# A change to a kernel

A Trainium2 kernel in raw Bass. Each change is traced through the code before it is run; then its result is given, and at the end why.

## The inputs

From the reference program:

~~~python
D_MODEL = 1024
BATCH = 1
SEQ = 512
DEPTH = 1
HG_HEADS = 8
HG_DK = 128
HG_DV = D_MODEL // HG_HEADS
HG_CHUNK = 64
RET_HEADS = 8
RET_DV = D_MODEL // RET_HEADS
RET_DK = RET_DV // 2
RET_CHUNK = 128
ROPE_BASE = 10000.0
EPS = 1e-6
HG_Q = HG_HEADS * HG_DK
HG_V = HG_HEADS * HG_DV
RET_Q = RET_HEADS * RET_DK
RET_V = RET_HEADS * RET_DV
SPLITS = [HG_Q, HG_Q, HG_V, HG_V, RET_Q, RET_Q, RET_V, RET_V, D_MODEL, D_MODEL]
D_IN = sum(SPLITS)
DEPTH_2 = 2
N_A_LAYERS = DEPTH_2 // 2
N_B_LAYERS = DEPTH_2 - N_A_LAYERS
CONV_WIDTH = 31
HEAD_DIM = 64
N_HEADS = D_MODEL // HEAD_DIM
N_KV_HEADS = N_HEADS // 4
GROUP = N_HEADS // N_KV_HEADS
WINDOW = 128
BLOCK = 128
N_BUCKETS = 32
MAX_DISTANCE = 128
D_FF = -(-8 * D_MODEL // (3 * 256)) * 256
NEG_INF = -1e30
_drawn_inputs = setup_inputs
def setup_inputs(seed=0):
    out = dict(first_inputs(seed))
    for name, value in second_inputs(seed + 1).items():
        if name != "x":
            out[name + "_2"] = value
    return out
def setup_inputs(seed=0):
    import zlib
    import numpy as np
    out = dict(_drawn_inputs(seed))
    spreads = {}
    factors = {'norm_g': 3.268,
     'b_ada': 3.12,
     'hg_lb_logits': 7.003,
     'hg_norm_g': 8.0,
     'ret_norm_g': 8.0,
     'conv_b_pw1_2': 3.627,
     'conv_ln_b_2': 3.868,
     'norm_kv_2': 4.274,
     'sinks_2': 8.0}
    for name, (base, spread) in spreads.items():
        noise = np.random.default_rng([zlib.crc32(name.encode()), seed]).standard_normal(out[name].shape)
        drawn = base * np.exp(spread * noise) if base else spread * noise
        out[name] = __import__('jax').numpy.asarray(drawn.astype(out[name].dtype))
    for name, factor in factors.items():
        out[name] = (out[name] * factor).astype(out[name].dtype)
    return out
~~~

## The kernel

This version passes the check below. Parts that the changes do not touch are left out, as marked.

~~~python
from contextlib import ExitStack
import numpy as np
import concourse.bass as bass
from concourse import mybir
F32 = mybir.dt.float32
F32R = mybir.dt.float32r
I32 = mybir.dt.int32
ACT = mybir.ActivationFunctionType
ALU = mybir.AluOpType
AX_X = mybir.AxisListType.X
P = 128
T = 512
D = 1024
KC = D // P
# ... lines 15 to 22 left out
ROT_HALF = RET_DK // 2
TAPS = 31
# ... lines 25 to 27 left out
AH = 16
KVH = 4
HD = 64
BAND = 256
REACH = 383
NEG = -1e30
ADA_CHUNKS = 2 * KC
# ... lines 35 to 47 left out
        for part, n in enumerate(FF_PARTS):
# ... lines 49 to 55 left out
START, QUADS = phase_starts()
VEC = {}
# ... lines 58 to 62 left out
    VEC[_name] = _at
    _at += _n
VECS = _at
# ... lines 66 to 69 left out
LAST_LOW = 2
class Steps:
    def __init__(self, eng, sem):
        self.eng, self.sem = eng, sem
        self.base, self.local, self.i, self.per = 0, 0, None, 0
    def enter(self, i, per):
        self.base, self.local, self.i, self.per = self.base + self.local, 0, i, per
    def leave(self, trips):
        assert self.local == self.per, (self.local, self.per)
        self.base, self.local, self.i, self.per = self.base + trips * self.per, 0, None, 0
    def mark(self, ins):
        ins.then_inc(self.sem, 1)
        self.local += 1
        return self.local
    def wait(self, local=None):
        v = self.base + (self.local if local is None else local)
        self.eng.wait_ge(self.sem, v if self.i is None else self.i * self.per + v)
    def done(self, ins):
        self.mark(ins)
        self.wait()
def program(nc, weights, ada_in, c_in, xT, vec_in, sinks_in, rel_in, ret_tab, lvl_in, eye_in, tri_in, hot_in, ident_in,
            rel_scratch, outT):
    ctx = ExitStack()
    with ctx:
        def sb(name, shape, dt=F32, where=ctx):
            return where.enter_context(nc.sbuf_tensor(name, shape, dt))
        def sem(name):
            return ctx.enter_context(nc.semaphore(name))
# ... lines 98 to 105 left out
        x0 = sb("x0", [P, KC, T], where=xa_mem)
        xa_mem.close()
        xa_hi = sb("xa_hi", [P, KC, T], F32R)
        xa_lo = sb("xa_lo", [P, KC, T], F32R)
        vec = sb("vec", [P, VECS])
        ones = sb("ones", [P, P])
        ident = sb("ident", [P, P])
# ... lines 113 to 118 stand in the diff
        rstd = sb("rstd", [P, T])
        hbuf = sb("hbuf", [P, 4, T])
        sink = sb("sink", [P, AH])
        sink_neg = sb("sink_neg", [P, AH])
        row_min = sb("row_min", [P, 2, NT])
        row_all = sb("row_all", [P, 2, NT])
        row_sum = sb("row_sum", [P, 2, NT])
# ... lines 126 to 134 left out
        mix_gain = sb("mix_gain", [P, KC], where=first)
# ... lines 136 to 138 left out
        ada_w = sb("ada_w", [P, ADA_CHUNKS, D], where=ada_mem)
        c_wide = sb("c_wide", [P, 2, D], where=ada_mem)
# ... lines 141 to 166 left out
        bias = sb("bias", [P, AH, BAND], where=second)
# ... lines 168 to 183 left out
        qT = sb("qT", [P, 2, T], where=attn_mem)
        scores = sb("scores", [P, 2, NT, BAND], where=attn_mem)
        pT = sb("pT", [P, 2, 2 * NT - 1, P], where=attn_mem)
        attn_mem.close()
        end_mem = ExitStack()
        y = sb("y", [P, KC, T], where=end_mem)
        end_mem.close()
# ... lines 191 to 196 stand in the diff
        tile_done = [sem(f"tile_done{j}") for j in range(SLOTS)]
        evicted = [sem(f"evicted{j}") for j in range(SLOTS)]
        bank_full = [sem(f"bank_full{b}") for b in range(4)]
        taken = [sem(f"taken{b}") for b in range(4)]
        act_own = sem("act_own")
        dve_own = sem("dve_own")
        consts_in = sem("consts_in")
        vec_loaded = sem("vec_loaded")
        c_loaded = sem("c_loaded")
        ada_loaded = [sem(f"ada_loaded{n}") for n in range(KC)]
        c_wide_ready = sem("c_wide_ready")
        x_in = [sem(f"x_in{n}") for n in range(2)]
        tabs_in = sem("tabs_in")
        res_in = sem("res_in")
        hot_in_sem = sem("hot_in_sem")
# ... lines 212 to 218 stand in the diff
        second_ready = sem("second_ready")
        both_ready = sem("both_ready")
        sum_done = sem("sum_done")
        rstd_ready = sem("rstd_ready")
        h_ready = sem("h_ready")
        xh_ready = sem("xh_ready")
        x_ready = sem("x_ready")
# ... lines 226 to 272 left out
        def vcol(name, c=0):
            return vec[:, VEC[name] + c:VEC[name] + c + 1]
        def vdyn(name, c):
            return vec[:, bass.ds(c + VEC[name], 1)]
# ... lines 277 to 292 left out
        X_MIX, X_CONV_IN, X_PW2, X_FF0, X_KV, X_Q, X_FF1 = range(7)
        U_LV = (0, 15)
        U_SC = (7, 22)
        U_AV = ((11, 12), (26, 27))
        U_NORM = ((13, 14), (28, 29))
        USES = (8, 8, 7, 7)
        block = ctx.enter_context(nc.Block())
        @block.sync
        def _(sp):
# ... lines 302 to 315 stand in the diff
            sp.dma_start(eye_mask[:], eye_in).then_inc(consts_in, 16)
            sp.dma_start(tri[:], tri_in).then_inc(consts_in, 16)
            sp.dma_start(sink[:], sinks_in.to_broadcast([P, AH])).then_inc(consts_in, 16)
            with sp.Fori(1, QUADS) as i:
                for j in range(SLOTS):
                    sp.wait_ge(lo_ready[j], i + 1)
                    load(i, j)
            for c in range(KC):
                sp.wait_ge(y_ready, c + 1)
                sp.dma_start(outT[c * P:(c + 1) * P, :], y[:, c, :]).then_inc(out_done, 16)
            sp.wait_ge(out_done, 16 * KC)
        @block.gpsimd
        def _(pool):
            TT = nc.gpsimd.tensor_tensor
            for j in range(SLOTS):
                pool.sem_inc(lo_ready[j], 1)
# ... lines 332 to 342 stand in the diff
                        w_low(p * (PAIR_CHUNKS // SLOTS) + (START["pairs"] + c // SLOTS), c % SLOTS)
            for c in range(FIRST_LOW):
                pool.wait_ge(m_hi, c + 1)
                TT(xa_lo[:, c, :], mixed[:, c, :], xa_hi[:, c, :].bitcast(F32), ALU.subtract).then_inc(m_lo, 1)
            w_low(START["w_out"], 3)
            with pool.Fori(START["w_out"] + 1, START["pw1"]) as i:
                for j in range(SLOTS):
                    w_low(i, j)
            for j in range(3):
                w_low(START["pw1"], j)
            def low(m):
                pool.wait_ge(glu_high, m + 1)
                TT(glu_lo[:, m % 2, :], glu[:, DVE_CONV + m, :], glu_hi[:, m % 2, :].bitcast(F32), ALU.subtract)\
                    .then_inc(glu_low, 1)
            pool.wait_ge(both_ready, 1)
            w_low(START["pw1"], 3)
            with pool.Fori(START["pw1"] + 1, START["pw2"]) as i:
                for j in range(SLOTS):
                    w_low(i, j)
            low(0)
            w_low(START["pw2"], 0)
            w_low(START["pw2"], 1)
            low(1)
            w_low(START["pw2"], 2)
            low(2)
            total = hbuf[:, 3, :]
            for n, c in enumerate(range(1, KC - 1)):
# ... lines 370 to 375 left out
                TT(total, conv[:, 0, :] if n == 0 else total, conv[:, c, :], ALU.add).then_inc(conv_sum, 1)
            w_low(START["pw2"], 3)
            with pool.Fori(START["pw2"] + 1, QUADS) as i:
                for j in range(SLOTS):
                    w_low(i, j)
        @block.scalar
        def _(act):
            own = Steps(act, act_own)
            def w_high(I, j):
                act.wait_ge(raw_in[j], I * 16 + 16)
                act.wait_ge(tile_done[j], I + 1)
                nc.scalar.copy(w_hi[:, j, :], w_raw[:, j, :]).then_inc(hi_ready[j], 1)
            def ahead(I, j):
                if not isinstance(I, int) or I * SLOTS + j + 3 < QUADS * SLOTS:
                    w_high(I + (j + 3) // SLOTS, (j + 3) % SLOTS)
            def full(I, j):
                act.wait_ge(tile_done[j], I + 2)
                return gps[:, j, :]
# ... lines 394 to 396 left out
                if c >= 2:
                    act.wait_ge(sum_done, SUMS[n] - KC + c - 1)
                nc.scalar.activation(sq[:, c % 2, :], src, ACT.Square).then_inc(sq_ready, 1)
            def rms_finish(n):
                act.wait_ge(sum_done, SUMS[n])
                own.done(nc.scalar.activation(lnv[:], aps[:, 0, :], ACT.Ln, bias=eps_col[:], scale=1.0 / D))
# ... lines 403 to 416 stand in the diff
            act.wait_ge(made, 1)
            rms_finish(RMS_MIX)
# ... lines 419 to 429 stand in the diff
                def chunk(c):
                    ahead(at(c), c % SLOTS)
                    return full(at(c), c % SLOTS)
                def bank(u):
                    act.wait_ge(bank_full[u % 4], p * USES[u % 4] + (u // 4 + 1))
                    return aps[:, u % 4, :]
                def decays(e):
                    act.wait_ge(exps_ready, p * 2 + (e + 1))
                    nc.scalar.activation(kt[:], kt[:], ACT.Exp)
                    nc.scalar.activation(hbuf[:, 0, :], hbuf[:, 0, :], ACT.Exp)
                    nc.scalar.activation(hbuf[:, 1, :], cum[:, e, :], ACT.Exp).then_inc(decay_ready, 1)
                def far_scores(e):
                    u = U_LV[e] + 5
                    nc.scalar.copy(at_h[:, P:T], bank(u)[:, 0:3 * P]).then_inc(taken[u % 4], 1)
                    b = bank(u + 1)
                    nc.scalar.copy(at_h[:, T + 2 * P:2 * T], b[:, 0:2 * P])
                    nc.scalar.copy(at_h[:, 2 * T + 3 * P:3 * T], b[:, 2 * P:3 * P]).then_inc(taken[(u + 1) % 4], 1)
                def head_square(e, r):
                    nc.scalar.activation(hbuf[:, 2 + r, :], bank(U_AV[e][r]), ACT.Square).then_inc(osq_ready, 1)
                def head_rstd(e):
# ... lines 450 to 456 left out
                    for r, dst in enumerate((lnv, rstd)):
                        u = U_NORM[e][r]
                        act.wait_ge(taken[u % 4], p * USES[u % 4] + (u // 4 + 2))
                        nc.scalar.activation(dst[:], dst[:], ACT.Exp, scale=-0.5).then_inc(hnorm, 1)
                for e in range(2):
                    nc.scalar.activation(forget[:, e, :], chunk(e), ACT.Sigmoid).then_inc(evicted[e], 1)
                act.wait_ge(gates_used, p * 4 + 1)
                for e in range(2):
                    nc.scalar.activation(sq[:, e, :], chunk(2 + e), ACT.Sigmoid).then_inc(q_sig, 1)
# ... lines 466 to 480 left out
                for n in range(2):
                    b = full(at(6 + n), 2 + n)
                    nc.scalar.copy(rqk[:, n, :], b)
                    for r in range(0, P, ROT_HALF):
                        o = r ^ ROT_HALF
                        last = nc.scalar.copy(unit[o:o + ROT_HALF, n, :], b[r:r + ROT_HALF, :])
                    last.then_inc(evicted[2 + n], 1)
# ... lines 488 to 494 left out
                def gate_product(c, e, first):
                    b = chunk(c) if c < PAIR_CHUNKS - 1 else full(at(c), c % SLOTS)
                    if first:
# ... lines 498 to 500 left out
                        nc.scalar.activation(sq[:, e, :], b, ACT.Sigmoid).then_inc(gate_sig, 1)
                    else:
                        act.wait_ge(evicted[(c - 2) % SLOTS], at(c - 2) + 2)
                        nc.scalar.activation(sq[:, e, :], b, ACT.Sigmoid).then_inc(evicted[c % SLOTS], 1)
# ... lines 505 to 523 left out
            act.dma_start(res[:], xT.rearrange("(k p) t -> p k t", p=P)).then_inc(res_in, 16)
            for c in range(KC):
                if c in (0, KC - 1):
                    act.wait_ge(mixed_ready, 2 * PAIRS + (0 if c == 0 else 1))
                nc.scalar.copy(xa_hi[:, c, :], mixed[:, c, :]).then_inc(m_hi, 1)
# ... lines 529 to 531 left out
            nc.scalar.copy(tap_hi[:], taps[:, :, DVE_CONV:]).then_inc(taps_high, 1)
# ... lines 533 to 549 left out
            nc.scalar.activation(sq[:, 0, :], lnv[:], ACT.Exp, scale=-1.0).then_inc(rstd_ready, 1)
# ... lines 551 to 553 left out
            nc.scalar.activation(sq[:, 0, :], lnv[:], ACT.Exp, scale=-0.5).then_inc(second_ready, 1)
            act.wait_ge(rel_copied, 2)
            act.dma_start(rel_scratch, rel_rows[:, None, :].to_broadcast([AH, P, REACH + 1])).then_inc(rel_out, 16)
            def diagonals(m, groups):
                hi, lo = ((diag_hi, diag_lo), (turn_hi, turn_lo))[m % 2]
                for g in groups:
                    for k in range(g * TAP_GROUP, min((g + 1) * TAP_GROUP, TAPS)):
                        nc.scalar.mul(hi[:, k, :], ident[:], tap_hi[:, k, m:m + 1].bitcast(F32))
                        last = nc.scalar.mul(lo[:, k, :], ident[:], tap_lo[:, k, m:m + 1].bitcast(F32))
                    last.then_inc(diag_ready, 1)
            def split_high(m):
                c = DVE_CONV + m
                act.wait_ge(evicted[2 * (c % 2)], START["pw1"] + c // 2 + 2)
                nc.scalar.copy(glu_hi[:, m % 2, :], glu[:, c, :]).then_inc(glu_high, 1)
            nc.scalar.preload_act_table(ACT.Sigmoid)
            act.wait_ge(taps_ready, 1)
            for c in range(KC):
# ... lines 571 to 576 left out
                nc.scalar.activation(conv[:, c, :], conv[:, c, :], ACT.Sigmoid, bias=vcol("b_pw1", c + KC)).then_inc(sig_ready, 1)
                if c == DVE_CONV:
                    act.wait_ge(rel_out, 16)
                    band = bass.AP(rel_scratch.tensor, P - 1, [[REACH, P], [P * (REACH + 1), AH], [1, BAND]])
                    act.dma_start(bias[:], band).then_inc(bias_in, 16)
# ... lines 582 to 600 left out
            for c in range(KC):
                act.wait_ge(h_ready, KC + c + 1)
                nc.scalar.activation(conv[:, c, :], hbuf[:, c % 4, :], ACT.Silu, bias=vcol("ln_b", c))
                nc.scalar.activation(xa_hi[:, c, :], hbuf[:, c % 4, :], ACT.Silu, bias=vcol("ln_b", c))\
                  .then_inc(xh_ready, 1)
# ... lines 606 to 608 left out
            def ffn(layer, hidden, n_next, gain=None, dst=None):
                for part, n in enumerate(FF_PARTS):
                    f0 = layer * FF_CHUNKS + sum(FF_PARTS[:part])
                    with act.Fori(0, n // 2) as i:
                        I = i + START[f"up{layer}{part}"]
                        for m in range(2):
# ... lines 615 to 619 left out
                            nc.scalar.copy(hidden[:, bass.ds(i * 2 + m, 1), :], hbuf[:, 2 * m:2 * m + 1, :]).then_inc(ff_hi, 1)
# ... lines 621 to 626 left out
            I = START["kv"]
# ... lines 628 to 650 left out
            def attention_high(c):
                act.wait_ge(o_full, c + 1)
                nc.scalar.copy(xb_hi[:, c, :], gps[:, c % SLOTS, :]).then_inc(o_hi, 1)
            def attention_exp(c):
                for e in range(2):
                    hh = 2 * c + e
                    for n in range(NT):
                        s = scores[:, e, n, P if n == 0 else 0:BAND]
                        act.wait_ge(min_ready, NT * hh + n + 1)
                        nc.scalar.activation(s, s, ACT.Exp, bias=row_min[:, e, n:n + 1], scale=-1.0,
                                             accum_out=row_sum[:, e, n:n + 1])
# ... lines 662 to 677 left out
        def _(dve):
            own = Steps(dve, dve_own)
            TT, TS, STT = nc.vector.tensor_tensor, nc.vector.tensor_scalar, nc.vector.scalar_tensor_tensor
# ... lines 681 to 690 left out
            def x_build(src, gain, hi, lo):
                dve.wait_ge(rstd_ready, RMS_LN + 1)
                def h(c):
                    STT(hbuf[:, c % 4, :], src[:, c, :], gain(c), rstd[:], ALU.mult, ALU.mult).then_inc(h_ready, 1)
                for c in range(3):
                    h(c)
                for c in range(KC):
                    dve.wait_ge(xh_ready, KC * X_PW2 + c + 1)
                    TT(lo[:, c, :], src[:, c, :], hi[:, c, :].bitcast(F32), ALU.subtract).then_inc(x_ready, 1)
                    if c + 3 < KC:
                        h(c + 3)
            def gain_low(b, c, gain, hi, lo):
                dve.wait_ge(xh_ready, KC * b + c + 1)
                STT(lo[:, c, :], res[:, c, :], gain(c), hi[:, c, :].bitcast(F32), ALU.mult, ALU.subtract).then_inc(x_ready, 1)
            nc.vector.memset(ones[:], 1.0)
            nc.vector.memset(eps_col[:], EPS).then_inc(made, 1)
            own.done(nc.vector.memset(reset[:], 1.0))
            own.done(nc.vector.memset(reset[:, :].rearrange("p (t s) -> p t s", s=P)[:, :, 0:1], 0.0))
            own.done(nc.vector.memset(at_h[:], 0.0))
            dve.wait_ge(vec_loaded, 16)
            l0, l1 = (vec[:, VEC[n]:VEC[n] + KC] for n in ("lb0", "lb1"))
            own.done(TT(lbt[:, 2, :], l0, l1, ALU.max))
            TT(lbt[:, 0, :], l0, lbt[:, 2, :], ALU.subtract)
# ... lines 714 to 747 stand in the diff
            own.done(nc.vector.reciprocal(lbt[:, 1, :], lbt[:, 0, :]))
            own.done(TT(lower[:], lbt[:, 2, :], lbt[:, 1, :], ALU.mult))
            own.done(TS(one_minus[:], lower[:], -1.0, 1.0, ALU.mult, ALU.add))
            with dve.Fori(0, PAIRS) as p:
                own.enter(p, PAIR_STEPS)
                def at(c):
                    return p * (PAIR_CHUNKS // SLOTS) + (START["pairs"] + c // SLOTS)
                def chunk(c):
                    return full(at(c), c % SLOTS)
                def was_evicted(c):
                    dve.wait_ge(evicted[c % SLOTS], at(c) + 2)
                def bank(u):
                    dve.wait_ge(bank_full[u % 4], p * USES[u % 4] + (u // 4 + 1))
                    return aps[:, u % 4, :]
                def was_taken(u):
                    dve.wait_ge(taken[u % 4], p * USES[u % 4] + (u // 4 + 2))
                def exponents(e):
                    x = cum[:, e, :]
                    for level in range(LEVELS):
                        left, right, mid = halves(x, level)
                        to_left, to_right, _ = halves(kt[:, level, :], level)
                        TT(to_left, mid, left, ALU.subtract)
                        TT(to_right, right, mid, ALU.subtract)
                    tiles = x.rearrange("p (t s) -> p t s", s=P)
                    TT(hbuf[:, 0, :].rearrange("p (t s) -> p t s", s=P),
                       tiles[:, :, P - 1:P].to_broadcast([P, NT, P]), tiles, ALU.subtract).then_inc(exps_ready, 1)
                def decayed(e):
# ... lines 775 to 784 left out
                    own.wait()
# ... lines 786 to 823 left out
                def normalize(e, r, dst):
                    u = U_AV[e][r]
                    dve.wait_ge(hnorm, p * 4 + (2 * e + r + 1))
                    TT(dst, aps[:, u % 4, :], (lnv, rstd)[r][:], ALU.mult).then_inc(taken[u % 4], 1)
# ... lines 828 to 840 left out
                own.wait()
                own.done(TS(key[:], forget[:], -1.0, 1.0, ALU.mult, ALU.add))
                TS(forget[:], forget[:], TINY, None, ALU.max).then_inc(f_ready, 1)
                for e in range(2):
                    dve.wait_ge(q_sig, p * 2 + (e + 1))
                    TT(q[:, e, :], gps[:, 2 + e, :], sq[:, e, :], ALU.mult).then_inc(evicted[2 + e], 1)
# ... lines 847 to 849 left out
                own.wait()
                exponents(0)
                for e in range(2):
                    c = GATE_CHUNKS[e]
                    dve.wait_ge(raw_in[c % SLOTS], at(c) * 16 + 16)
                    own.done(nc.vector.tensor_tensor_reduce(
                        hbuf[:, 2:4, :].rearrange("p e t -> p (e t)"), w_raw[:, c % SLOTS, :], silu_c, op0=ALU.mult, op1=ALU.add,
                        scale=1.0, scalar=0.0, accum_out=gate_sum[:, e:e + 1]))
# ... lines 858 to 869 left out
                for n in range(2):
# ... lines 871 to 873 left out
                    TT(rqk[:, n, :], rqk[:, n, :], unit[:, n, :], ALU.add).then_inc(rot_ready, 1)
# ... lines 875 to 899 left out
                TT(mixed[:, bass.ds(p * 2, 1), :], gates[:, 0:1, :], gates[:, 2:3, :], ALU.add).then_inc(mixed_ready, 1)
# ... lines 901 to 907 left out
                TT(mixed[:, bass.ds(p * 2 + 1, 1), :], gates[:, 1:2, :], gates[:, 3:4, :], ALU.add).then_inc(mixed_ready, 1)
                own.leave(PAIRS)
            dve.wait_ge(m_lo, FIRST_LOW)
            for c in range(FIRST_LOW, KC):
                dve.wait_ge(m_hi, c + 1)
                dve.wait_ge(mixed_ready, 2 * PAIRS + 1)
                TT(xa_lo[:, c, :], mixed[:, c, :], xa_hi[:, c, :].bitcast(F32), ALU.subtract).then_inc(m_lo, 1)
# ... lines 915 to 918 left out
            TT(tap_lo[:], taps[:, :, DVE_CONV:], tap_hi[:].bitcast(F32), ALU.subtract).then_inc(taps_ready, 1)
# ... lines 920 to 987 left out
            def gate(c, I, j, scaled_at):
                dve.wait_ge(sig_ready, c + 1)
                own.wait(scaled_at)
                STT(glu[:, c, PAD:], gps[:, j, :], vcol("b_pw1", c), conv[:, c, :], ALU.add, ALU.mult).then_inc(evicted[j], 1)
# ... lines 992 to 1004 left out
            for c in range(KC):
                STT(conv[:, c, :], aps[:, 1, :], -1.0 / D, conv[:, c, :], ALU.mult, ALU.add).then_inc(center_done, 1)
            dve.wait_ge(center_done, KC)
            dve.wait_ge(x_ready, KC * X_PW2)
# ... lines 1009 to 1011 left out
            def ffn(layer, hidden_hi, hidden_lo, norm, n_next, build=None):
                dve.wait_ge(rstd_ready, norm + 1)
                for part, n in enumerate(FF_PARTS):
                    f0 = layer * FF_CHUNKS + sum(FF_PARTS[:part])
                    with dve.Fori(0, n // 2) as i:
                        I = i + START[f"up{layer}{part}"]
                        for m in range(2):
# ... lines 1019 to 1026 left out
                            TT(hidden_lo[:, bass.ds(i * 2 + m, 1), :], hbuf[:, 2 * m:2 * m + 1, :],
                               hidden_hi[:, bass.ds(i * 2 + m, 1), :].bitcast(F32), ALU.subtract).then_inc(ff_lo, 1)
                    if part < len(FF_PARTS) - 1:
                        with dve.Fori(0, KC // SLOTS) as i:
                            for j in range(SLOTS):
                                r = res[:, bass.ds(i * SLOTS + j, 1), :]
                                full(i + START[f"down{layer}{part}"], j)
                                TT(r, gps[:, j:j + 1, :], r, ALU.add).then_inc(evicted[j], 1)
# ... lines 1035 to 1046 left out
            def attention_min(c):
                for e in range(2):
                    hh = 2 * c + e
                    dve.wait_ge(s_full, hh + 1)
                    for n in range(NT):
                        k = slice(P if n == 0 else 0, BAND)
                        o = (n % 2) * BAND
                        nc.vector.tensor_tensor_reduce(
                            scores[:, e, n, k], aps[:, 2 * e + n // 2, o + k.start:o + k.stop], bias[:, hh, k],
                            op0=ALU.add, op1=ALU.min, scale=1.0, scalar=sink_neg[:, hh:hh + 1],
                            accum_out=row_min[:, e, n:n + 1]).then_inc(min_ready, 1)
# ... lines 1058 to 1066 left out
            def attention_low(c):
                dve.wait_ge(o_hi, c + 1)
                TT(xb_lo[:, c, :], gps[:, c % SLOTS, :], xb_hi[:, c, :].bitcast(F32), ALU.subtract).then_inc(o_lo, 1)
# ... lines 1070 to 1083 left out
            for c in range(KC):
                STT(y[:, c, :], res[:, c, :], vcol("norm_final", c), rstd[:], ALU.mult, ALU.mult).then_inc(y_ready, 1)
        @block.tensor
        def _(pe):
            mm = nc.tensor.matmul
# ... lines 1089 to 1093 left out
            def dense(I, j, x, blocks=KC, operand=None, part=None):
                k0, k1 = part or (0, blocks)
                if k0 == 0:
                    ready(I, j)
                for k in range(k0, k1):
                    if operand is not None:
                        operand(k)
                    w = slice(k * P, (k + 1) * P)
                    mm(gps[:, j, :], w_hi[:, j, w], x[0][:, k, :], start=k == 0, stop=False)
                    mm(gps[:, j, :], w_hi[:, j, w], x[1][:, k, :], start=False, stop=False)
                    last = mm(gps[:, j, :], w_lo[:, j, w], x[0][:, k, :], start=False, stop=k == blocks - 1)
                if k1 == blocks:
                    last.then_inc(tile_done[j], 1)
            def dense_behind(I, j, x, high, low):
# ... lines 1108 to 1113 left out
                for k in range(KC):
                    low(k)
                    last = mm(gps[:, j, :], w_hi[:, j, k * P:(k + 1) * P], x[1][:, k, :], start=False, stop=k == KC - 1)
                last.then_inc(tile_done[j], 1)
            def dense_tokens(I, j, x):
                ready(I, j)
                ready(I, j + 1)
                for t in range(NT):
                    tok = slice(t * P, (t + 1) * P)
                    out = gps[:, j + t // 2, 2 * (t % 2) * P:2 * (t % 2 + 1) * P]
                    for k in range(KC):
                        w = slice(k * P, (k + 1) * P)
                        wh, wl = w_hi[:, j:j + 2, w], w_lo[:, j:j + 2, w]
                        mm(out, x[0][:, k, tok], wh, start=k == 0, stop=False)
                        mm(out, x[1][:, k, tok], wh, start=False, stop=False)
                        last = mm(out, x[0][:, k, tok], wl, start=False, stop=k == KC - 1)
                last.then_inc(tile_done[j + 1], 1)
            def sum_squares(n, c):
                pe.wait_ge(sq_ready, KC * n + c + 1)
                mm(aps[:, 0, :], ones[:], sq[:, c % 2, :], start=c == 0, stop=c == KC - 1).then_inc(sum_done, 1)
            def sum_running(n, double=False, columns=False):
                pe.wait_ge(sq_used, USED[n] + KC - 2)
                pe.wait_ge(sq_ready, KC * n + KC)
                mm(aps[:, 0, :], ones[:], lnv[:], start=True, stop=False)
                last = mm(aps[:, 0, :], ones[:], sq[:, 1, :], start=False, stop=True)
                if double:
                    mm(aps[:, 1, :], ones[:], hbuf[:, 2, :], start=True, stop=False)
                    last = mm(aps[:, 1, :], ones[:], hbuf[:, 1, :], start=False, stop=True)
                if columns:
                    for t in range(NT):
                        tok = slice(t * P, (t + 1) * P)
                        mm(aps[:, 2, t:t + 1], lnv[:, tok], ones[:, 0:1], start=True, stop=False)
                        last = mm(aps[:, 2, t:t + 1], sq[:, 1, tok], ones[:, 0:1], start=False, stop=True)
                last.then_inc(sum_done, 1)
            def x_wait(b):
                return lambda k: pe.wait_ge(x_ready, KC * b + k + 1)
            xa, xb = (xa_hi, xa_lo), (xb_hi, xb_lo)
# ... lines 1151 to 1161 stand in the diff
                def feature(c):
                    dense(at(c), c % SLOTS, xa)
                def bank(u):
                    pe.wait_ge(taken[u % 4], p * USES[u % 4] + (u // 4 + 1))
                    return aps[:, u % 4, :]
                def was_taken(u):
                    pe.wait_ge(taken[u % 4], p * USES[u % 4] + (u // 4 + 2))
                def hgrn_levels(e):
                    u = U_LV[e]
                    for n, levels in enumerate(LEVEL_BANKS):
# ... lines 1172 to 1174 left out
                        for m, level in enumerate(levels):
                            for t in range(NT):
                                h = P // 2
                                o = m * T // 2 + t * h
                                last = mm(b[:, o:o + h], kt[:, level, t * P:(t + 1) * P], qt[:, level, t * h:(t + 1) * h],
                                          start=True, stop=True)
                        last.then_inc(bank_full[(u + n) % 4], 1)
                def hgrn_rest(e):
                    u = U_LV[e] + len(LEVEL_BANKS)
                    b = bank(u)
                    for t in range(NT):
                        s = slice(t * P, (t + 1) * P)
                        last = mm(b[:, s], key[:, e, s], q[:, e, s], start=True, stop=True)
                    last.then_inc(bank_full[u % 4], 1)
# ... lines 1189 to 1203 left out
                def attend(e, r):
# ... lines 1205 to 1216 left out
                    for j in range(NT):
                        last = mm(b[:, j * P:], val[:, j, r, e * P:(e + 1) * P], at_x[:, j * (T + P):(j + 1) * T],
                                  start=j == 0, stop=j == NT - 1)
                    last.then_inc(bank_full[u % 4], 1)
                def head_sum(e, r):
                    u = U_NORM[e][r]
                    pe.wait_ge(osq_ready, p * 4 + (2 * e + r + 1))
                    mm(bank(u), ones[:], hbuf[:, 2 + r, :], start=True, stop=True).then_inc(bank_full[u % 4], 1)
# ... lines 1225 to 1265 left out
            def layer_then(phase, quads, x, operand, between):
                I = START[phase]
# ... lines 1268 to 1274 left out
            dense_behind(START["w_out"], 0, xa, lambda k: pe.wait_ge(m_hi, k + 1), lambda k: pe.wait_ge(m_lo, k + 1))
# ... lines 1276 to 1278 left out
            mm(aps[0:AH, 3, 0:REACH + 1], rel[:], hot[:], start=True, stop=True).then_inc(rel_full, 1)
            layer_then("pw1", KC // 2, xb, x_wait(X_CONV_IN), lambda: sum_running(RMS_FIRST, double=True))
            for m in range(PE_CONV):
# ... lines 1282 to 1284 left out
                for k in range(TAPS):
# ... lines 1286 to 1290 left out
                    last = mm(out, lo[:, k, :], glu_hi[:, m % 2, src], start=False, stop=k == TAPS - 1)
                last.then_inc(conv_full, 1)
# ... lines 1293 to 1295 left out
            mm(aps[:, 1, :], ones[:], conv[:, KC - 1, :], start=False, stop=True).then_inc(mean_done, 1)
            for c in range(KC):
                sum_squares(RMS_LN, c)
            dense_behind(START["pw2"], 0, xa, lambda k: pe.wait_ge(xh_ready, KC * X_PW2 + k + 1), x_wait(X_PW2))
            layer("pw2", xa, first=1)
            def ffn(layer_n, b, norm, x, hidden):
                for part, n in enumerate(FF_PARTS):
                    f0 = layer_n * FF_CHUNKS + sum(FF_PARTS[:part])
                    up = f"up{layer_n}{part}"
                    if part == 0:
                        layer_then(up, n // 2, x, x_wait(b), lambda: sum_running(norm))
# ... lines 1307 to 1319 left out
            I = START["kv"]
            for j in range(2):
                dense(I, j, xb, operand=x_wait(X_KV) if j == 0 else None)
# ... lines 1323 to 1325 left out
            def band_scores(c):
# ... lines 1327 to 1329 left out
                for n in range(NT):
                    k0 = max(n - 1, 0) * P
                    o = (n % 2) * BAND + (P if n == 0 else 0)
                    for e in range(2):
                        rows = slice(e * HD, (e + 1) * HD)
                        last = mm(aps[:, 2 * e + n // 2, o:(n % 2 + 1) * BAND], qT[rows, c % 2, n * P:(n + 1) * P],
                                  kT[rows, c // 4, k0:(n + 1) * P], start=True, stop=True)
                        if n == NT - 1:
                            last.then_inc(s_full, 1)
            def band_probs(c, e):
                pe.wait_ge(p_ready, 2 * c + e + 1)
                for x in range(2 * NT - 1):
                    n, half = (x + 1) // 2, (x + 1) % 2
                    last = nc.tensor.transpose(aps[:, 2 * e + x // 4, (x % 4) * P:(x % 4 + 1) * P],
                                               scores[:, e, n, half * P:(half + 1) * P], ident[:])
                last.then_inc(pt_full, 1)
            def band_values(c):
                pe.wait_ge(pt_ready, 2 * c + 2)
                for n in range(NT):
                    tiles = [(n, 0)] if n == 0 else [(n - 1, 2 * n - 1), (n, 2 * n)]
                    for m, (kb, x) in enumerate(tiles):
                        for e in range(2):
                            g = 2 * (c // 4) + e
                            last = mm(gps[e * HD:(e + 1) * HD, c % SLOTS, n * P:(n + 1) * P], vtok[:, kb, g * HD:(g + 1) * HD],
                                      pT[:, e, x, :], start=m == 0, stop=m == len(tiles) - 1)
                last.then_inc(o_full, 1)
            def queries(c, k0=0, k1=KC):
                if k0 == 0 and c >= SLOTS:
                    pe.wait_ge(o_lo, c - SLOTS + 1)
                dense(START["q"] + c // SLOTS, c % SLOTS, xa, operand=x_wait(X_Q) if c == 0 else None, part=(k0, k1))
            def out_part(j, k0, k1):
                if k0 == 0:
                    pe.wait_ge(o_lo, SLOTS + j + 1)
                dense(START["w_o"], j, xb, operand=lambda k: pe.wait_ge(o_lo, k + 1), part=(k0, k1))
# ... lines 1364 to 1399 left out
def chunk(w):
    blocks = w.shape[0] // P
    out = np.zeros((P, KC * P), np.float32)
    out[:, :blocks * P] = w.reshape(blocks, P, P).transpose(1, 0, 2).reshape(P, blocks * P)
    return out
# ... lines 1405 to 1407 left out
def weight_stream(w_ada, w_in, w_out, pw1, pw2, w_kv, w_q, w_o, up, down):
# ... lines 1409 to 1418 left out
    for p in range(PAIRS):
# ... lines 1420 to 1422 left out
        out += [turned(w_ada, 2 * KC + a), turned(w_ada, 2 * KC + b)] + tokens(w_in, rv + a)
# ... lines 1424 to 1436 left out
        f = 0
        for n in FF_PARTS:
            for c in range(f, f + n):
                out += [cols(up[layer], c), cols(up[layer], FF_CHUNKS + c)]
            out += [cols(down[layer][f * P:(f + n) * P], c) for c in range(KC)]
            f += n
# ... lines 1443 to 1450 stand in the diff
    ang = (np.arange(T, dtype=np.float32)[:, None] * inv[None, :]).astype(np.float32)
    cos, sin = (np.tile(f(ang.astype(np.float64)).T, (2, 1)) for f in (np.cos, np.sin))
    sin[:ROT_HALF] *= -1.0
    tab = np.zeros((PAIRS, P, 4, T))
    t = np.arange(T)
    for h in range(HEADS):
        rows = slice((h % 2) * RET_DK, (h % 2 + 1) * RET_DK)
# ... lines 1458 to 1461 left out
    lvl = np.zeros((P, LEVELS, P // 2), np.int32)
# ... lines 1463 to 1468 left out
    tri = (np.arange(T)[None, :] >= np.arange(P)[:, None]).astype(np.float32)
    hot = np.zeros((33, REACH + 1), np.float32)
# ... lines 1471 to 1481 left out
def kernel(**inputs):
# ... lines 1483 to 1505 left out
    aps = {k: nc.dram_tensor(f"{k}_dram", v.shape, mybir.dt.from_np(v.dtype), kind="ExternalInput").ap()
# ... lines 1507 to 1512 left out
~~~

## The check

Each version is built for the chip and then run in the instruction-level simulator with its race detector on. The run must end, and the outputs must be finite and agree with the reference within bounds. A version can fail by a data race, a semaphore race, a deadlock, NaN or inf, wrong values, a read of memory that it has not written, or a refusal by the build. The simulator fills memory that was never written with NaN and refuses most reads of bytes that still belong to an earlier tile.

## Change 1, to the kernel above

~~~diff
--- before.py
+++ after.py
@@ -113,6 +113,7 @@
         eps_col = sb("eps_col", [P, 1])
         mod = sb("mod", [P, 3 * KC])
         conv_gain = sb("conv_gain", [P, KC])
+        c_col = sb("c_col", [P, 2, KC])
         r_col = sb("r_col", [P, 2, NT])
         sq = sb("sq", [P, 2, T])
         lnv = sb("lnv", [P, T])
@@ -191,6 +192,7 @@
         second.close()
         gps = ctx.enter_context(nc.psum_tensor("gps", [P, SLOTS, T], F32))
         aps = ctx.enter_context(nc.psum_tensor("aps", [P, 4, T], F32))
+        shift_at = [aps[:, 1, 0:1], aps[:, 2, 0:1], aps[:, 3, 0:1], gps[:, 3, 0:1]]
         raw_in = [sem(f"raw_in{j}") for j in range(SLOTS)]
         hi_ready = [sem(f"hi_ready{j}") for j in range(SLOTS)]
         lo_ready = [sem(f"lo_ready{j}") for j in range(SLOTS)]
@@ -212,7 +214,9 @@
         made = sem("made")
         lb_shift = sem("lb_shift")
         lb_exp = sem("lb_exp")
-        mod_ready = sem("mod_ready")
+        c_sig = sem("c_sig")
+        c_col_ready = sem("c_col_ready")
+        shift_full = sem("shift_full")
         sq_ready = sem("sq_ready")
         sq_used = sem("sq_used")
         double_ready = sem("double_ready")
@@ -302,14 +306,14 @@
             def load(I, j):
                 sp.dma_start(w_raw[:, j, :], weights[bass.ds(I * SLOTS + j, 1)].rearrange("a p c -> p (a c)"))\
                   .then_inc(raw_in[j], 16)
-            for c in range(KC):
-                if c < 2:
-                    k = slice(c * KC // 2, (c + 1) * KC // 2)
-                    sp.dma_start(x0[:, k, :], xT.rearrange("(k p) t -> p k t", p=P)[:, k, :]).then_inc(x_in[c], 16)
+            for c in range(2):
+                k = slice(c * KC // 2, (c + 1) * KC // 2)
+                sp.dma_start(x0[:, k, :], xT.rearrange("(k p) t -> p k t", p=P)[:, k, :]).then_inc(x_in[c], 16)
+            for c in range(KC):
                 sp.dma_start(ada_w[:, 2 * c:2 * c + 2, :], ada_in[2 * c:2 * c + 2].rearrange("c p k -> p c k"))\
                   .then_inc(ada_loaded[c], 16)
-                if 2 <= c < 5:
-                    load(0, c - 2)
+                if c in (2, 4, 6):
+                    load(0, c // 2 - 1)
             load(0, 3)
             sp.dma_start(ident[:], ident_in).then_inc(consts_in, 16)
             sp.dma_start(lvl_mask[:], lvl_in.rearrange("p (l c) -> p l c", l=LEVELS)).then_inc(consts_in, 16)
@@ -332,11 +336,8 @@
             def w_low(I, j):
                 pool.wait_ge(hi_ready[j], I + 1)
                 TT(w_lo[:, j, :], w_raw[:, j, :], w_hi[:, j, :].bitcast(F32), ALU.subtract).then_inc(lo_ready[j], 1)
-            for c in range(KC - LAST_LOW):
-                if c < 3:
-                    w_low(0, c)
-                pool.wait_ge(xh_ready, c + 1)
-                TT(xa_lo[:, c, :], hbuf[:, c % 4, :], xa_hi[:, c, :].bitcast(F32), ALU.subtract).then_inc(x_ready, 1)
+            for c in range(3):
+                w_low(0, c)
             with pool.Fori(0, PAIRS) as p:
                 for c in range(SLOTS - 1, PAIR_CHUNKS + SLOTS - 1):
                     if c not in GATE_CHUNKS:
@@ -403,14 +404,16 @@
                 nc.scalar.activation(rstd[:], lnv[:], ACT.Exp, scale=-0.5).then_inc(rstd_ready, 1)
             def gain_high(dst, c, gain):
                 nc.scalar.mul(dst[:, c, :], res[:, c, :], gain(c)).then_inc(xh_ready, 1)
+            act.dma_start(vec[:], vec_in).then_inc(vec_loaded, 16)
             act.dma_start(c_wide[:, 0, :], c_in.to_broadcast([P, D])).then_inc(c_loaded, 16)
-            act.dma_start(vec[:], vec_in).then_inc(vec_loaded, 16)
             nc.scalar.preload_act_table(ACT.Sigmoid)
+            act.wait_ge(vec_loaded, 16)
+            nc.scalar.activation(c_col[:, 1, :], vec[:, VEC["c"]:VEC["c"] + KC], ACT.Sigmoid).then_inc(c_sig, 1)
             for c in range(KC):
                 if c % (KC // 2) == 0:
                     act.wait_ge(x_in[c // (KC // 2)], 16)
                 rms_square(RMS_MIX, c, x0[:, c, :])
-                if c == KC // 2 - 1:
+                if c == 1:
                     act.wait_ge(c_loaded, 16)
                     nc.scalar.activation(c_wide[:, 1, :], c_wide[:, 0, :], ACT.Sigmoid).then_inc(c_wide_ready, 1)
             tables()
@@ -419,11 +422,13 @@
             act.wait_ge(lb_shift, 1)
             nc.scalar.activation(lbt[:, 2:4, :], lbt[:, 0:2, :], ACT.Exp).then_inc(lb_exp, 1)
             for c in range(KC):
-                if c < 3:
-                    w_high(0, c)
+                if c in (0, 4, 6):
+                    w_high(0, max(0, c // 2 - 1))
+                act.wait_ge(shift_full, c + 1)
+                own.mark(nc.scalar.activation(mod[:, c:c + 1], shift_at[c % len(shift_at)], ACT.Identity, bias=vcol("b_ada", c)))
                 act.wait_ge(h_ready, c + 1)
-                own.done(nc.scalar.activation(hbuf[:, c % 4, :], hbuf[:, c % 4, :], ACT.Identity, bias=mod[:, c:c + 1]))
-                nc.scalar.copy(xa_hi[:, c, :], hbuf[:, c % 4, :]).then_inc(xh_ready, 1)
+                own.wait()
+                nc.scalar.activation(xa_hi[:, c, :], hbuf[:, c % 4, :], ACT.Identity, bias=mod[:, c:c + 1]).then_inc(xh_ready, 1)
             with act.Fori(0, PAIRS) as p:
                 def at(c):
                     return p * (PAIR_CHUNKS // SLOTS) + (START["pairs"] + c // SLOTS)
@@ -714,34 +719,38 @@
             TT(lbt[:, 1, :], l1, lbt[:, 2, :], ALU.subtract).then_inc(lb_shift, 1)
             own.done(TT(conv_gain[:], vec[:, VEC["final_g"]:VEC["final_g"] + KC], vec[:, VEC["norm_mix"]:VEC["norm_mix"] + KC],
                         ALU.mult))
+            dve.wait_ge(c_sig, 1)
+            TT(c_col[:, 0, :], vec[:, VEC["c"]:VEC["c"] + KC], c_col[:, 1, :], ALU.mult).then_inc(c_col_ready, 1)
             dve.wait_ge(c_wide_ready, 1)
             own.done(TT(c_wide[:, 0, :], c_wide[:, 0, :], c_wide[:, 1, :], ALU.mult))
             def modulation(c):
                 dve.wait_ge(ada_loaded[c], 16)
-                for n, col in ((2 * c, KC + c), (2 * c + 1, c)):
-                    own.mark(nc.vector.tensor_tensor_reduce(
-                        ada_w[:, n, :], ada_w[:, n, :], c_wide[:, 0, :], op0=ALU.mult, op1=ALU.add, scale=1.0,
-                        scalar=vcol("b_ada", col), accum_out=mod[:, col:col + 1]))
-                own.wait()
-                own.mark(STT(mix_gain[:, c:c + 1], mod[:, KC + c:KC + c + 1], 1.0, vcol("norm_g", c), ALU.add, ALU.mult))
+                col = KC + c
+                own.done(nc.vector.tensor_tensor_reduce(
+                    ada_w[:, 2 * c, :], ada_w[:, 2 * c, :], c_wide[:, 0, :], op0=ALU.mult, op1=ALU.add, scale=1.0,
+                    scalar=vcol("b_ada", col), accum_out=mod[:, col:col + 1]))
+                own.mark(STT(mix_gain[:, c:c + 1], mod[:, col:col + 1], 1.0, vcol("norm_g", c), ALU.add, ALU.mult))
+                return own.local
             def scaled_input(c):
                 if c == 0:
                     dve.wait_ge(rstd_ready, RMS_MIX + 1)
                 if c >= 4:
                     dve.wait_ge(x_ready, c - 3)
-                own.wait()
+                own.wait(gain_at[c])
                 STT(hbuf[:, c % 4, :], x0[:, c, :], mix_gain[:, c:c + 1], rstd[:], ALU.mult, ALU.mult).then_inc(h_ready, 1)
             def input_low(c):
                 dve.wait_ge(xh_ready, c + 1)
-                dve.wait_ge(x_ready, c)
-                TT(xa_lo[:, c, :], hbuf[:, c % 4, :], xa_hi[:, c, :].bitcast(F32), ALU.subtract).then_inc(x_ready, 1)
-            for c in range(KC):
-                modulation(c)
-                if c >= 2:
-                    for n in range(0, 3) if c == 2 else (c,):
-                        scaled_input(n)
-            for c in range(KC - LAST_LOW, KC):
+                STT(xa_lo[:, c, :], hbuf[:, c % 4, :], mod[:, c:c + 1], xa_hi[:, c, :].bitcast(F32), ALU.add, ALU.subtract)\
+                    .then_inc(x_ready, 1)
+            gain_at = {c: modulation(c) for c in range(4)}
+            for c in range(3):
+                scaled_input(c)
+            for c in range(KC):
+                if c + 4 < KC:
+                    gain_at[c + 4] = modulation(c + 4)
                 input_low(c)
+                if c + 3 < KC:
+                    scaled_input(c + 3)
             own.done(nc.vector.tensor_copy(silu_c, c_wide[:, 0, :]))
             dve.wait_ge(lb_exp, 1)
             own.done(TT(lbt[:, 0, :], lbt[:, 2, :], lbt[:, 3, :], ALU.add))
@@ -1151,11 +1160,31 @@
             pe.wait_ge(made, 1)
             for c in range(KC):
                 sum_squares(RMS_MIX, c)
-            for k in range(KC - 3):
+            def shift(c):
+                pe.wait_ge(ada_loaded[c], 16)
+                if c >= len(shift_at):
+                    pe.wait_ge(xh_ready, c - len(shift_at) + 1)
+                for k in range(KC):
+                    last = mm(shift_at[c % len(shift_at)], ada_w[:, 2 * c + 1, k * P:(k + 1) * P], c_col[:, 0, k:k + 1],
+                              start=k == 0, stop=k == KC - 1)
+                last.then_inc(shift_full, 1)
+            def opening(c, k0, k1):
+                dense(START["pairs"], c, xa, operand=x_wait(X_MIX) if c == 0 else None, part=(k0, k1))
+            pe.wait_ge(c_col_ready, 1)
+            for c in range(5):
+                shift(c)
+            opening(0, 0, 2)
+            shift(5)
+            opening(0, 2, 4)
+            shift(6)
+            opening(1, 0, 4)
+            shift(7)
+            opening(0, 4, 5)
+            opening(1, 4, 5)
+            opening(2, 0, 5)
+            for k in range(5, KC):
                 for c in range(3):
-                    dense(START["pairs"], c, xa, operand=x_wait(X_MIX) if c == 0 else None, part=(k, k + 1))
-            for c in range(3):
-                dense(START["pairs"], c, xa, operand=x_wait(X_MIX) if c == 0 else None, part=(KC - 3, KC))
+                    opening(c, k, k + 1)
             def pair(p):
                 def at(c):
                     return p * (PAIR_CHUNKS // SLOTS) + (START["pairs"] + c // SLOTS)
@@ -1443,8 +1472,8 @@
     assert len(out) == QUADS * SLOTS
     return np.stack([chunk(w) for w in out])
 def ada_chunks(w_ada):
-    order = [n for c in range(KC) for n in (KC + c, c)]
-    return np.stack([np.ascontiguousarray(w_ada[:, c * P:(c + 1) * P].T) for c in order])
+    return np.stack([m for c in range(KC) for m in (np.ascontiguousarray(w_ada[:, (KC + c) * P:(KC + c + 1) * P].T),
+                                                    chunk(w_ada[:, c * P:(c + 1) * P]))])
 def shape_constants():
     lin = np.linspace(0.0, 1.0, RET_DK // 2, dtype=np.float32)
     inv = (np.float32(1.0) / np.power(np.float32(10000.0), lin)).astype(np.float32)
~~~

### Trace

**Step 1. Hunks in order.**
- New SBUF tensor `c_col` [P, 2, KC] fp32, 64 bytes per partition of data.
- `shift_at`: one column each in aps banks 1, 2, 3 and gps bank 3.
- Semaphores: `mod_ready` goes; `c_sig`, `c_col_ready`, `shift_full` come.
- SP: both halves of `x0` load first, then the ada pairs; slots 0, 1, 2 load after ada pairs 2, 4, 6.
- Pool: all `xa_lo` work for `X_MIX` is removed; three `w_low(0, c)` stay.
- ACT prologue: `vec` DMA first, sigmoid of vec column "c" into `c_col[:, 1]`, wide sigmoid at c == 1.
- ACT input loop: `w_high` at c = 0, 4, 6; `mod[:, c]` from PSUM; `xa_hi` in one activation.
- DVE: `c_col[:, 0]`, scale only in `modulation`, new lookahead, all eight `input_low`.
- PE: `shift`, `opening`, a new order of the first three tiles.
- Host: odd ada chunks are now laid out by `chunk`.

**Step 2. Data layout of the shift.** For chunk c the host emits the transposed scale matrix at index 2c and `chunk(w_ada[:, c*P:(c+1)*P])` at 2c+1. Both are [128, 1024], so the stack keeps 16 chunks. Element [p, k*128+m] is w[k*128+p, m]. The matmul uses `ada_w[:, 2*c+1, k*P:(k+1)*P]` as lhsT and `c_col[:, 0, k:k+1]` as rhs, giving the sum over p and k of w[k*128+p, m] times silu(c)[k*128+p], if vec column "c" holds c as [p, k]. `KC + c` remains the scale column and c the shift column. Both operands are fp32 and the output is [128, 1] fp32, legal for TensorE.

**Step 3. Does `VEC["c"]` exist?** The table's entries are in lines 58 to 62, left out and unchanged, as is the host filling of `vec_in`. Neither can be settled here. The diff adds no entry, so the name must already be there or the build stops with a KeyError. This remains an open risk.

**Step 4. `c_col` chain.** ACT waits `vec_loaded` 16, writes `c_col[:, 1]`, increments `c_sig`. DVE has waited `vec_loaded`, waits `c_sig` 1, writes `c_col[:, 0]`, increments `c_col_ready`; PE waits it before `shift(0)`. Each element is written before its first read. `b_ada` on ACT is behind its own vec wait.

**Step 5. PSUM reuse.** gps and aps together fill the eight banks. Shifts 0 to 3 use aps 1, aps 2, aps 3, gps 3. Shift 4 returns to aps 1 after `xh_ready` 1. ACT increments that with `xa_hi[0]`, issued after `own.wait()` on the activation that read shift 0. Shift 5 waits 2, shift 7 waits 4. When ACT reads bank c % 4, can PE write it? Only shift c+4 returns, and it needs xh_ready c+1. Openings write gps 0, 1, 2, which no shift uses, so no collision and no cleared bits: the Trainium skill's PSUM page makes a starting matmul clear `has_written` over its whole bank, but here each open group has its own.
The sum of squares used aps 0, likewise apart. The first pair use of gps 3 or aps 1 to 3 follows `opening(0, 7, 8)`, which waits `x_ready` 8; DVE gives that after `xh_ready` 8, after ACT's last shift read. The banks are free by then.

**Step 6. ACT loop.** c = 0: `w_high(0, 0)`, `shift_full` 1, mod[0], `h_ready` 1, own wait, xa_hi[0]. c = 4: max(0, 1) gives slot 1; c = 6 gives slot 2. So slots 0, 1, 2 are each converted once. The mark before the h_ready wait is counted by the later `own.wait()` with no other mark between. The RAW on mod[:, c] therefore has a semaphore, which the vector page's warning about a ScalarE result used as a later operand requires.

**Step 7. DVE loop.** `gain_at` gets modulations 0 to 3. Each does the reduce with `own.done`, then marks the gain and returns its count. `scaled_input` 0 to 2 waits `own.wait(gain_at[c])`, a count already issued by this engine. Trip 0: modulation(4), input_low(0), scaled_input(3) into hbuf slot 3, unused so far. Trip 1: modulation(5), input_low(1), scaled_input(4) into slot 0 after `x_ready` 1, so input_low(0) has finished, and ACT's read had finished at xh_ready 1. Trip 4: input_low(4), scaled_input(7) into slot 3 after `x_ready` 4. Trips 5 to 7 only lower. Total `x_ready` is 8 from one engine, the former total; the base `KC * b` of later waits is intact.

**Step 8. `input_low` values.** `xh_ready` c+1 follows ACT's read of hbuf and of mod[:, c], so h and mod[:, c] are both complete. The STT gives (h + mod) - high, where high is the same sum rounded. DVE no longer needs ACT's in-place hbuf. Its pointer scalar and tensors all start at partition 0, so the quadrant hang does not arise. `xa_lo` moves from Pool to DVE; its readers wait `x_ready`.

**Step 9. Old `x0` bytes.** `x0` comes from `xa_mem`, closed before `xa_hi` and `xa_lo` are allocated, so they may overlap; lines 98 to 105 hide the offset. ACT writes xa_hi[c] after h_ready c+1, as it did. DVE writes xa_lo[c] after xh_ready c+1, where at least as many `x0` chunks have been read as that wait implied for Pool. Every old safe ordering through these semaphores survives.

**Step 10. Old `ada_w` bytes.** PE is a new reader. DVE writes only index 2c in place and PE reads 2c+1, both after `ada_loaded[c]` 16. Who overwrites the region later? DVE work after input_low(7) follows xh_ready 8, hence `shift_full` 8; ACT waits it directly. Pool, now ahead, touches only w_lo, w_raw and w_hi until semaphores derived from those engines. SP's constants already had no wait behind the ada loads, so they could not share those bytes. That closes it for the printed writers.

**Step 11. Is there a cycle?** PE runs shifts 0 to 4 (the fifth needs xh_ready 1), then `opening(0, 0, 2)`, needing x_ready 2 and slot 0. ACT c = 0 and 1 need only shifts already issued. Shift 5 follows. `opening(0, 2, 4)` needs x_ready 4: ACT c = 2, 3 need shifts 2, 3, and scaled_input(3) needs only input_low(0). Shift 6, then `opening(1, 0, 4)` needs slot 1, converted at ACT c = 4, which needs shift 4. Shift 7 needs xh_ready 4. `opening(2, 0, 5)` needs slot 2, converted at c = 6 before that trip's shift wait. Pool lowers 0, 1, 2 in that order. DVE's modulation(7) needs only DMA. Every wait looks back.

**Step 12. Opening coverage.** Tile 0: 0-2, 2-4, 4-5, then 5, 6, 7. Tile 1: 0-4, 4-5, then the rest. Tile 2: 0-5, then the rest. Each starts at k = 0 once, stops at k = 7 once and increments `tile_done` once. Tiles 1 and 2 have no operand waits, but tile 0 waited first for each k: 4 before tile 1's first four, 5 before the fifth.

**Step 13. Remaining items.** No printed line used `mod_ready`. Semaphores grow by two net. The SBUF total cannot be formed; growth is tiny.

**Step 14. Weighing.** No fault was reached. The riskiest new access is PE's write of a shift over the column ACT reads, closed by `pe.wait_ge(xh_ready, c - len(shift_at) + 1)`. What remains is unseen: the vec entry "c" and hidden overlays. The forecast is a pass.

Verdict before the run: it passes the check (chance of passing: 84 in 100).

### Result

The version passed the check. It also gave the right result on a Trainium2 chip.

## Why change 1 passed

A near version failed with a data race:

~~~text
PsumBankConflict: PSUM bank conflict (core 0): Activation READ(aps) and the earlier PE WRITE(aps) both use PSUM bank 5, partitions 0-31, and nothing orders them: the earlier instruction is PE instruction #32 and engine Activation is only synchronized with PE instructions through #16.
Prior Instruction I-4063 :  PE Matmult out=[dt.float32@aps_set+514:[[2048, 128], [1, 1]]] in=[dt.float32@c_col_set+7:[[16, 128], [1, 1]], dt.float32@ada_w_set+6016:[[16384, 128], [1, 128]]] start_tensor_calc=False stop_tensor_calc=True tile_size=(128, 128) tile_position=(0, 0)  update:S[shift_full]++1
[cut]
~~~

From that version to this one:

~~~diff
--- before.py
+++ after.py
@@ -193,4 +193,5 @@
         gps = ctx.enter_context(nc.psum_tensor("gps", [P, SLOTS, T], F32))
         aps = ctx.enter_context(nc.psum_tensor("aps", [P, 4, T], F32))
+        shift_at = [aps[:, 1, 0:1], aps[:, 2, 0:1], aps[:, 3, 0:1], gps[:, 3, 0:1]]
         raw_in = [sem(f"raw_in{j}") for j in range(SLOTS)]
         hi_ready = [sem(f"hi_ready{j}") for j in range(SLOTS)]
@@ -425,5 +426,5 @@
                     w_high(0, max(0, c // 2 - 1))
                 act.wait_ge(shift_full, c + 1)
-                own.mark(nc.scalar.activation(mod[:, c:c + 1], aps[:, 1, c:c + 1], ACT.Identity, bias=vcol("b_ada", c)))
+                own.mark(nc.scalar.activation(mod[:, c:c + 1], shift_at[c % len(shift_at)], ACT.Identity, bias=vcol("b_ada", c)))
                 act.wait_ge(h_ready, c + 1)
                 own.wait()
@@ -734,4 +735,6 @@
                 if c == 0:
                     dve.wait_ge(rstd_ready, RMS_MIX + 1)
+                if c >= 4:
+                    dve.wait_ge(x_ready, c - 3)
                 own.wait(gain_at[c])
                 STT(hbuf[:, c % 4, :], x0[:, c, :], mix_gain[:, c:c + 1], rstd[:], ALU.mult, ALU.mult).then_inc(h_ready, 1)
@@ -1160,6 +1163,8 @@
             def shift(c):
                 pe.wait_ge(ada_loaded[c], 16)
+                if c >= len(shift_at):
+                    pe.wait_ge(xh_ready, c - len(shift_at) + 1)
                 for k in range(KC):
-                    last = mm(aps[:, 1, c:c + 1], ada_w[:, 2 * c + 1, k * P:(k + 1) * P], c_col[:, 0, k:k + 1],
+                    last = mm(shift_at[c % len(shift_at)], ada_w[:, 2 * c + 1, k * P:(k + 1) * P], c_col[:, 0, k:k + 1],
                               start=k == 0, stop=k == KC - 1)
                 last.then_inc(shift_full, 1)
~~~

The rule comes from the message and the PSUM page: two engines must not be in one PSUM bank and quadrant unordered, even at different columns. In the near version every shift wrote `aps[:, 1, c:c + 1]`. ACT waited only `shift_full` for its own column, so PE could already be writing a later column of that bank.

The message fits. Eight sums of squares plus eight matmuls of `shift(0)` make PE #16, the point ACT had reached. #32 ends `shift(2)`: `aps` offset 514 is bank 1, column 2, and `ada_w` offset 6016 is chunk 5, k = 7. With gps filling four banks, aps bank 1 is bank 5. The other side is likely the read of column 0, made after `shift_full` 1.

Here `shift_at` gives four successive shifts four banks, and `pe.wait_ge(xh_ready, c - len(shift_at) + 1)` holds each return. `shift(4)` needs `xh_ready` 1, which comes from the `xa_hi` activation issued after `own.wait()` on the read of shift 0; `shift(7)` needs 4. Openings stay in gps 0 to 2. The pass in the simulator and the right result on the chip agree with this order.

The trace in hindsight. The forecast was right. Step 5 decided it: only shift c+4 returns to a bank, after ACT's read, and the waits 1, 2 and 4 recount correctly. Step 11 has one false clause: slot 1 "converted at ACT c = 4, which needs shift 4". `w_high(0, 1)` stands before that trip's `act.wait_ge(shift_full, c + 1)`, so it needs only trips 0 to 3, `shift_full` 4; the absence of a cycle stands. Step 3 left `VEC["c"]` open, and the build and right values settle it. Steps 9 and 10 rested partly on unseen overlays, Step 10 inferring from the old constant loads; the pass reports no fault there.

To carry over. When small results move into PSUM and another engine reads each while the producer continues, check bank by bank that the next write to that bank waits for the reader; separate columns of one bank give no protection.
